# A change to a kernel

A Trainium2 kernel in raw Bass. Each change is traced through the code before it is run; then its result is given, and at the end why.

## The inputs

From the reference program:

~~~python
D_MODEL = 1024
BATCH = 1
SEQ = 2048
DEPTH = 2
DEC_BATCH = 8
DEC_SEQ = 8
PAST_LEN = 16384
PAGE_SIZE = 128
N_EVEN = (DEPTH + 1) // 2
N_ODD = DEPTH // 2
RET_HEADS = 4
RET_DK = 64
RET_DV = 128
RET_CHUNK = 64
RET_ROPE_BASE = 10000.0
RET_Q = RET_HEADS * RET_DK
RET_V = RET_HEADS * RET_DV
RWKV_HEADS = 8
RWKV_N = 64
RWKV_W = RWKV_HEADS * RWKV_N
RWKV_LORA_W = 64
RWKV_LORA_A = 64
RWKV_GN_EPS = 64e-5
SHIFT_W = 3 * RWKV_W + RWKV_LORA_W + RWKV_LORA_A
GDN_HEADS = 8
GDN_DK = 128
GDN_DV = 128
GDN_CONV = 4
GDN_CHUNK = 64
GDN_QK = GDN_HEADS * GDN_DK
GDN_VW = GDN_HEADS * GDN_DV
GDN_QKV = 2 * GDN_QK + GDN_VW
E_IN = 2 * RET_Q + 2 * RET_V + SHIFT_W + RWKV_W
E_MIX = RET_V + RWKV_W
O_IN = GDN_QKV + GDN_VW + 2 * GDN_HEADS
O_MIX = GDN_VW
NORM_EPS = 1e-6
L2_EPS = 1e-12
kernel_name = 'hybrid_retention_rwkv7_gdn_step'
~~~

The reference program's inputs, by name, type and shape:

~~~text
x_prompt: float32 [1, 2048, 1024]
x_sample: float32 [8, 8, 1024]
state_ret: float32 [1, 8, 4, 64, 128]
state_rwkv: float32 [1, 8, 8, 64, 64]
state_shift: float32 [1, 8, 1664]
state_gdn: float32 [1, 8, 8, 128, 128]
state_conv: float32 [1, 8, 3, 3072]
norm_e: float32 [1, 1024]
w_in_e: float32 [1, 1024, 3712]
rwkv_mu: float32 [1, 1664]
rwkv_w0: float32 [1, 512]
rwkv_w2: float32 [1, 64, 512]
rwkv_a0: float32 [1, 512]
rwkv_a2: float32 [1, 64, 512]
rwkv_kk: float32 [1, 512]
rwkv_ka: float32 [1, 512]
rwkv_rk: float32 [1, 8, 64]
rwkv_ln_w: float32 [1, 512]
rwkv_ln_b: float32 [1, 512]
ret_norm_w: float32 [1, 512]
w_out_e: float32 [1, 1024, 1024]
norm_o: float32 [1, 1024]
w_in_o: float32 [1, 1024, 4112]
gdn_conv_w: float32 [1, 4, 3072]
gdn_a_log: float32 [1, 8]
gdn_dt_bias: float32 [1, 8]
gdn_norm_w: float32 [1, 128]
w_out_o: float32 [1, 1024, 1024]
final_norm: float32 [1024]
~~~

## The kernel

This version passes the check below. Parts that the changes do not touch are left out, as marked.

~~~python
import concourse.bass as bass
import numpy as np
# ... lines 3 to 8 stand in the diff
P = 128
D = 1024
KD = D // P
SEQ, DEC_B, DEC_T = 2048, 8, 8
# ... lines 13 to 19 stand in the diff
NORM_EPS, L2_EPS, GN_EPS = 1e-6, 1e-12, 64e-5
RH, RDK, RDV = 4, 64, 128
WH, WN = 8, 64
W = WH * WN
NSH = (3 * W + 128) // P
E_TOK = 2 * RH * RDK + 2 * RH * RDV + W
GH, GD = 8, 128
NQ = 3 * GH
GCONV = 4
HALO = GCONV - 1
# ... lines 30 to 35 stand in the diff
def end_phase(nc, sems):
# ... lines 37 to 59 stand in the diff
        def sb(n, shape):
# ... lines 61 to 82 stand in the diff
        s_tc = sem("xnT_written")
        s_full = [sem(f"slot{j}_full") for j in range(R)]
        s_ca = [sem(f"slot{j}_copied_by_act") for j in range(R)]
        s_cv = [sem(f"slot{j}_copied_by_dve") for j in range(R)]
        s_st = [sem(f"slot{j}_stored") for j in range(R)]
        s_id = sem("ident_ready")
# ... lines 89 to 96 stand in the diff
            nc.gpsimd.memset(eps[:], NORM_EPS)
            nc.gpsimd.memset(ident[:], 0.0)
# ... lines 99 to 129 stand in the diff
                    sp.wait_ge(s_cv[j], use)
                    if kind == "tok":
                        sp.dma_start(tok_out[bass.ds((m * MAC + a) * P, P), b:b + D],
                                     stage[j][:].rearrange("p a c -> p (a c)")).then_inc(s_st[j], 16)
                    elif kind == "rest":
# ... lines 135 to 239 stand in the diff
                    pe.wait_ge(s_ca[j], use)
                    pe.wait_ge(s_cv[j], use)
# ... lines 242 to 263 stand in the diff
            with pe.Fori(0, NM // 2) as i:
                for half in range(2):
                    step(2 * i + half, half, MAC, MAC)
            step(NM, 0, 1, 0)
    end_phase(nc, sems)
def bc(ap, n):
    shape = list(ap.shape)
    return ap.unsqueeze(len(shape)).to_broadcast(shape + [n])
def bc1(ap, n):
    shape = list(ap.shape)
    return ap.unsqueeze(1).to_broadcast([shape[0], n] + shape[1:])
LEVELS = [1 << j for j in range(7)]
def seg_tables(seg):
    t = np.arange(P)
    same = (t[:, None] // seg) == (t[None, :] // seg)
    strict = (same & (t[:, None] < t[None, :])).astype(np.float32)
# ... lines 280 to 288 left out
        for half in range(2):
# ... lines 290 to 301 left out
def first_blocks(dve, nc, IL, TT, lev, done):
# ... lines 303 to 305 left out
    nc.vector.tensor_tensor(TT[:, :, 1, :], IL[:], bc1(lev[:, 0:P], 8), ALU.mult).then_inc(done, 1)
# ... lines 307 to 313 left out
def rotary_table():
    half = RDK // 2
    step = np.arange(half, dtype=np.float32) * (np.float32(1.0) / np.float32(half - 1))
    inv = np.float32(1.0) / (10000.0 ** step.astype(np.float64)).astype(np.float32)
# ... lines 318 to 324 left out
def mix_even_phase(nc, t_in, out):
    ctx = ExitStack()
    sems = []
    with ctx:
        def sb(n, shape):
            return ctx.enter_context(nc.sbuf_tensor(f"me_{n}", shape, F32))
        def sem(n):
            return new_semaphore(nc, sems, f"me_{n}")
        tok = [sb(f"tok{j}", [P, E_TOK]) for j in range(2)]
        sh = [sb(f"sh{j}", [P, NSH, P + 1]) for j in range(2)]
        rot = [sb(f"rot{j}", [P, RDK]) for j in range(2)]
        x_sb = [sb(f"x{j}", [P, D]) for j in range(2)]
        w_out = sb("w_out", [P, KD, D])
# ... lines 338 to 341 left out
        par = sb("par", [P, NSH + 5 * 4])
# ... lines 343 to 345 left out
        ident = lev[:, 7 * P:8 * P]
# ... lines 347 to 366 left out
        xs = sb("xs", [P, NSH, P])
# ... lines 368 to 393 left out
        mix = sb("mix", [P, D])
        mixT = sb("mixT", [P, KD, P])
        last = sb("last", [P, NSH])
        srw = tok[1][:].rearrange("p (b q v) -> p b q v", b=4, q=DEC_B)
        sre = [x_sb[1][:].rearrange("p (q v) -> p q v", q=DEC_B),
               sh[1][:].rearrange("p b c -> p (b c)")[:, 0:D].rearrange("p (q v) -> p q v", q=DEC_B)]
        sh9 = MG[:].rearrange("p h w c -> p (h w c)")[:, 0:NSH * NS + NSH * DEC_B].rearrange(
            "p (b q t) -> p b q t", b=NSH, q=DEC_B)
        shift_in = sb("shift_in", [P, NSH, DEC_B])
# ... lines 403 to 405 left out
        bk = [ctx.enter_context(nc.psum_tensor(f"me_b{j}", [P, 512], F32)) for j in range(8)]
# ... lines 407 to 409 left out
        s_in = [sem(f"tile{j}_loaded") for j in range(2)]
        s_x = [sem(f"x{j}_loaded") for j in range(2)]
        E = {n: sem(n) for n in (
# ... lines 413 to 417 left out
            "mix_turned mixT_written projected h_ready h_stored mid_scaled").split()}
# ... lines 419 to 439 left out
        block = ctx.enter_context(nc.Block())
# ... lines 441 to 455 left out
        def fixed(eng, n):
            return Tile(eng, (n - 1) % 2, (n + 1) // 2, n, n + 1, n - 1, 4 * (n - 1), NL * (n - 1), n == NT)
        def run(eng, prep, main, tail):
            prep(fixed(eng, 1))
            main(None, fixed(eng, 1), fixed(eng, 2))
            with eng.Fori(0, PT // 2 - 1) as i:
# ... lines 462 to 471 left out
        def _(sp):
            def load_in(j, row):
                for dst, src in ((sh[j][:], t_in["ch_e"][:, :, bass.ds(row + (FRONT - 1), P + 1)]),
                                 (tok[j][:], t_in["tok_e"][bass.ds(row, P), :]), (rot[j][:], t_in["rot"][bass.ds(row, P), :])):
                    sp.dma_start(dst, src).then_inc(s_in[j], 16)
            def load_x(j, row):
                sp.dma_start(x_sb[j][:], t_in["x"][bass.ds(row, P), :]).then_inc(s_x[j], 16)
            def store(t, row):
                t.wait("h_ready")
                sp.dma_start(out["h"][bass.ds(row, P), :], x_sb[t.half][:]).then_inc(E["h_stored"], 16)
            load_in(0, 0)
            for dst, src in ((tab, "tab_e"), (lev, "lev"), (pair, "pair"), (seqs, "seqs"), (par, "par_e"),
                             (rows, "rows_e"), (lora, "lora")):
                sp.dma_start(dst[:], t_in[src]).then_inc(s_c, 16)
            load_in(1, P)
            sp.dma_start(w_out[:], t_in["w_out_e"]).then_inc(s_c, 16)
            load_x(0, 0)
            load_x(1, P)
            def step(prev, row):
                for name in ("xs_ready", "gates_ready", "ret_delta_ready"):
                    prev.wait(name)
                load_in(prev.half, row + 2 * P)
                store(prev, row)
                sp.wait_ge(E["h_stored"], prev.n0 * 16)
                load_x(prev.half, row + 2 * P)
# ... lines 497 to 507 left out
            sp.dma_start(out["shift_p"], last[:]).then_inc(s_so, 16)
            sp.wait_ge(E["h_stored"], 16 * PT)
            for dst, src in ((tab[:], "tab_s"), (shift_in[:], "shift_s_in"), (srw, "rwkv_s_in"),
                             (sre[0], "ret_s_in0"), (sre[1], "ret_s_in1")):
                sp.dma_start(dst, t_in[src]).then_inc(s_smp, 16)
# ... lines 513 to 520 left out
            sp.wait_ge(E["h_stored"], 16 * NT)
        @block.gpsimd
        def _(pool):
            def mul(o, a, b):
                return nc.gpsimd.tensor_tensor(o, a, b, ALU.mult)
            def prep(t):
# ... lines 527 to 552 left out
                mul(z[:], z[:], bc(par[:, 29:33], P)).then_inc(E["bonus_in"], 1)
# ... lines 554 to 572 left out
            for n in ("rotated", "k_scaled", "q_scaled", "bonus_in", "ret_mixed"):
                pool.sem_inc(E[n], 1)
# ... lines 575 to 577 left out
            nc.gpsimd.tensor_copy(last[:], sh[1][:, :, P]).then_inc(s_setup2, 1)
            pool.wait_ge(s_smp, 5 * 16)
            pool.wait_ge(s_in[0], (NT + 1) // 2 * N_IN)
# ... lines 581 to 590 left out
        def _(act):
            def A(o, i, f, **kw):
                return nc.scalar.activation(o, i, f, **kw)
            def turned_q_k(t):
# ... lines 595 to 597 left out
                A(qkT[:], heads(bk[0], P), ACT.Copy).then_inc(E["qkT_written"], 1)
            def inputs(t):
# ... lines 600 to 602 left out
                A(tw[64:P, :], xs[64:P, NSH - 1, :], ACT.Copy).then_inc(E["lora_in"], 1)
                t.wait("kk_raw")
                t.before("sums_ready")
                A(sq[:], kkr[:], ACT.Square).then_inc(E["squares_ready"], 1)
# ... lines 607 to 623 left out
            def gates(t):
# ... lines 625 to 627 left out
                A(gth[t.half][:], tok[t.half][:, D:2 * D], ACT.Tanh, scale=0.5).then_inc(E["gates_tanh"], 1)
            def token_major(t):
# ... lines 630 to 635 left out
                A(tokV[j][:], heads(bk[6], WN), ACT.Copy).then_inc(E["tok_written"], 1)
                t.wait("o_ready")
                t.before2("ret_mixed")
                A(osb[j][:], heads(bk[5], RDV), ACT.Copy).then_inc(E["o_copied"], 1)
            def squares(t):
                t.wait("centered")
                A(osq(t), osb[t.half][:], ACT.Square)
                A(yq[:], yb[:], ACT.Square).then_inc(E["y_squared"], 1)
# ... lines 644 to 646 left out
            def turned_mix(t):
# ... lines 648 to 650 left out
                A(mixT[:, 4:8, :], heads(bk[1], P), ACT.Copy).then_inc(E["mixT_written"], 1)
# ... lines 652 to 668 left out
            def main(prev, t, nxt):
                t.wait("first_turned")
                A(TT[:, 0:4, 0, :], heads(bk[2], P), ACT.Copy)
                A(TT[:, 4:8, 0, :], heads(bk[3], P), ACT.Copy).then_inc(E["T_written"], 1)
# ... lines 673 to 695 left out
                A(yb[:], heads(bk[0], WN), ACT.Copy).then_inc(E["y_copied"], 1)
# ... lines 697 to 700 left out
            for n in ("gates_tanh", "qkT_written", "lora_in", "squares_ready", "lora_tanh", "exps_ready", "tok_written",
                      "o_copied", "T_written", "y_copied", "y_squared", "roots_ready", "mixT_written"):
                act.sem_inc(E[n], 1)
# ... lines 704 to 710 left out
        def _(dve):
# ... lines 712 to 727 left out
            def shift(t):
# ... lines 729 to 736 left out
                last_row, row, new, flat = shift_of(t)
# ... lines 738 to 741 left out
            def shifted(t):
                last_row, row, new, flat = shift_of(t)
                tt(new, new, row, AD).then_inc(E["xs_ready"], 1)
                dve.drain()
                t.before("squares_ready")
                tt(kkr[:], xs[:, 4:8, :], bc(par[:, 25:29], P), M).then_inc(E["kk_raw"], 1)
            def gates(t):
                g = gth[t.half]
                t.wait("gates_tanh")
                stt(g[:], g[:], 1.0, tok[t.half][:, D:2 * D], AD, M).then_inc(E["gates_ready"], 1)
# ... lines 752 to 765 left out
            def scaled_k(t):
# ... lines 767 to 770 left out
                tt(kf[:], kf[:], xs[:, 4:8, :], M).then_inc(E["k_ready"], 1)
# ... lines 772 to 868 left out
            def residual(t):
                j = t.half
                dve.wait_ge(s_x[j], t.uses * 16)
# ... lines 872 to 941 left out
            ts(rows[:, 0:W], rows[:, 0:W], 0.5, None, M, ALU.bypass).then_inc(s_setup, 1)
            for n in ("xs_ready", "kk_raw", "gates_ready", "decays_ready", "k_ready", "factors_ready", "mid_scaled",
                      "n2_ready", "att_written", "ret_state_new", "first_T", "rhs_copied", "u_scaled", "wk_state_new",
                      "centered", "stats_ready", "rstd_ready", "mixed", "h_ready"):
                dve.sem_inc(E[n], 1)
# ... lines 947 to 966 left out
            for h in range(RH):
# ... lines 968 to 973 left out
                for c in range(2):
                    part = sre[b][p0:p0 + 64, 4 * c:4 * c + 4, :]
# ... lines 976 to 979 left out
            dve.sem_inc(s_smpout, 1)
        @block.tensor
        def _(pe):
# ... lines 983 to 1058 left out
            def product(t, banks, side, done):
                for k in range(0, 4, 2):
                    for b in (k, k + 1):
                        for h in range(2):
                            p0 = 64 * h
                            last_op = mm(bk[banks[k + h]][:, (b - k) * 256:(b - k + 1) * 256], BK[p0:p0 + 64, side, b, :],
                                         KR[t.half][p0:p0 + 64, b].rearrange("p w c -> p (w c)"))
                            if b > k:
                                last_op.then_inc(done, 1)
# ... lines 1068 to 1202 left out
            for n in ("qk_turned", "lora_ready", "scores_ready", "sums_ready", "turned_ready", "o_ready", "ret_delta_ready",
                      "first_turned", "rhs_ready", "u_ready", "y_ready", "wk_delta_ready", "mix_turned", "projected"):
                pe.sem_inc(E[n], 1)
# ... lines 1206 to 1233 left out
def mix_odd_phase(nc, t_in, out):
    ctx = ExitStack()
    sems = []
    with ctx:
        def sb(n, shape):
            return ctx.enter_context(nc.sbuf_tensor(f"mo_{n}", shape, F32))
        def sem(n):
            return new_semaphore(nc, sems, f"mo_{n}")
        G, H = GH, GH
        CW = P + HALO
        tok = [sb(f"z{j}", [P, D]) for j in range(2)]
# ... lines 1245 to 1249 left out
        ident = lev[:, 7 * P:8 * P]
# ... lines 1251 to 1254 left out
        fin = sb("fin", [P, D])
        alog = sb("alog", [P, 2 * H])
        eps = sb("eps", [P, 1])
# ... lines 1258 to 1275 left out
        R = sb("R", [P, H, GD])
        Wv = sb("Wv", [P, H, GD])
        Wd = sb("Wd", [P, H, GD])
        S = sb("S", [P, H, GD])
# ... lines 1280 to 1286 left out
        pieces = [cin1[:, k * D:(k + 1) * D] for k in range(3)] + [h_sb[1][:], tok[1][:]] + [sb("sg", [P, D])[:]] + [a[1][:].rearrange("p h c -> p (h c)") for a in (o1, tokK)]
# ... lines 1288 to 1305 left out
        s_in = [sem(f"tile{j}_loaded") for j in range(2)]
        s_late = [sem(f"gates_and_h{j}_loaded") for j in range(2)]
# ... lines 1308 to 1372 left out
        def _(sp):
            def load_in(j, row):
                sp.dma_start(cin[j][:], t_in["ch_o"][:, :, bass.ds(row + (FRONT - HALO), CW)]).then_inc(s_in[j], 16)
            def load_late(j, row):
                sp.dma_start(tok[j][:], t_in["tok_o"][bass.ds(row, P), 0:D]).then_inc(s_late[j], 16)
                sp.dma_start(h_sb[j][:], t_in["h"][bass.ds(row, P), :]).then_inc(s_late[j], 16)
            for dst, src in ((ba[:], t_in["tok_o"][:, D:D + 2 * H].rearrange("(n p) c -> p n c", p=P)),
# ... lines 1380 to 1382 left out
                sp.dma_start(dst, src).then_inc(s_c, 16)
            load_in(0, 0)
            load_in(1, P)
            sp.dma_start(w_out[:], t_in["w_out_o"]).then_inc(s_c, 16)
            load_late(0, 0)
            load_late(1, P)
            def store(t, row):
                t.wait("y_ready")
                sp.dma_start(out["y"][bass.ds(row, P), :], h_sb[t.half][:]).then_inc(E["y_stored"], 16)
            def step(prev, conv, row):
                sp.wait_ge(s_conv, conv)
                load_in(prev.half, row + 2 * P)
                store(prev, row)
                sp.wait_ge(E["y_stored"], prev.n0 * 16)
                load_late(prev.half, row + 2 * P)
# ... lines 1398 to 1407 left out
            for h in range(H):
                sp.dma_start(sg[h], t_in["gdn_s_in"][:, h]).then_inc(s_smp, 16)
# ... lines 1410 to 1416 left out
            sp.wait_ge(E["y_stored"], 16 * NT)
        @block.gpsimd
        def _(pool):
# ... lines 1420 to 1453 left out
            for n in ("masked_g", "decays_masked", "values_scaled", "gates_weighted"):
                pool.sem_inc(E[n], 1)
# ... lines 1456 to 1469 left out
            pool.sem_inc(s_lay, 1)
# ... lines 1471 to 1473 left out
        def _(act):
# ... lines 1475 to 1480 left out
            def first_taps(t, k):
# ... lines 1482 to 1487 left out
                for b in range(8 * k, 8 * k + 8):
                    src, dst = window(t, b, 0)
# ... lines 1490 to 1503 left out
            def squares(t):
                act.wait_ge(s_cq, t.three + 2)
                A(th[:, 0:16, :], c[:, 0:16, :], ACT.Square).then_inc(E["squares_ready"], 1)
# ... lines 1507 to 1511 left out
            def keys(t):
# ... lines 1513 to 1516 left out
                A(tokK[j][:, 4:8, :], heads(bk[0], P), ACT.Copy).then_inc(E["keys_written"], 1)
            def values(t):
# ... lines 1519 to 1521 left out
                A(tokV[:, 4:8, :], heads(bk[4], P), ACT.Copy, scale=0.5).then_inc(E["values_written"], 1)
# ... lines 1523 to 1532 left out
            def gates(t):
# ... lines 1534 to 1536 left out
                A(gate[:].rearrange("p h c -> p (h c)"), tok[t.half][:], ACT.Tanh, scale=0.5).then_inc(E["gates_tanh"], 1)
# ... lines 1538 to 1540 left out
            def turned_mix(t):
# ... lines 1542 to 1544 left out
                A(mixT[:, 4:8, :], heads(bk[4], P), ACT.Copy).then_inc(E["mixT_written"], 1)
            def final_root(t):
# ... lines 1547 to 1550 left out
                A(fs[:, 1:2], fs[:, 0:1], ACT.Sqrt, scale=1.0 / D, bias=eps[:]).then_inc(E["h_squared"], 1)
# ... lines 1552 to 1561 left out
            def main(prev, t, nxt):
# ... lines 1563 to 1570 left out
                A(TT[:, 4:8, 0, :], heads(bk[XB[1]], P), ACT.Copy).then_inc(E["T_written"], 1)
# ... lines 1572 to 1603 left out
                A(osq(t)[:], o1[t.half][:], ACT.Square).then_inc(E["o_squared"], 1)
# ... lines 1605 to 1618 left out
            act.sem_inc(s_pro, 1)
# ... lines 1620 to 1625 left out
            act.sem_inc(s_pro, 1)
            for n in ("gates_tanh", "decay_exp", "squares_ready", "roots_ready", "keys_written", "values_written", "qs_scaled", "T_written",
                      "o_squared", "rms_ready", "mixT_written", "h_squared"):
                act.sem_inc(E[n], 1)
# ... lines 1630 to 1635 left out
        def _(dve):
# ... lines 1637 to 1647 left out
            def decay_rows(t):
# ... lines 1649 to 1651 left out
                nc.vector.tensor_copy(gs[t.half][:], gall[:, t.index].rearrange("p a b -> p a b") if isinstance(t.index, int) else
                                      gall[:, bass.ds(t.index, 1)].rearrange("p n a b -> p (n a) b")).then_inc(E["gs_ready"], 1)
            def taps(t, k, which):
# ... lines 1655 to 1659 left out
                for tap in which:
                    for b in range(8 * k, 8 * k + 8):
                        src, dst = window(t, b, tap)
# ... lines 1663 to 1666 left out
            def silu(t, k):
                dve.wait_ge(s_th, t.three + (k + 1))
                part = c[:, 8 * k:8 * k + 8, :]
                stt(part, th[:, 8 * k:8 * k + 8, :], 1.0, part, AD, M).then_inc(s_cq, 1)
            def lengths(t):
                s_ = scales[t.half]
                t.wait("sums_ready")
                ts(s_.ss, bk[2][:, 0:16], 4 * L2_EPS, None, AD, ALU.bypass).then_inc(E["sums_read"], 1)
# ... lines 1675 to 1715 left out
            def gates(t):
                gf = gate[:].rearrange("p h c -> p (h c)")
                t.wait("gates_tanh")
                stt(gf, gf, 1.0, tok[t.half][:], AD, M).then_inc(E["gates_ready"], 1)
# ... lines 1720 to 1749 left out
            def final_norm(t):
# ... lines 1751 to 1754 left out
                stt(hj[:], hj[:], fs[:, 2:3], fin[:], M, M).then_inc(E["y_ready"], 1)
# ... lines 1756 to 1827 left out
            ts(m, y, -1.0, None, M, ALU.bypass)
            ts(gw[:], gw[:], 0.5, None, M, ALU.bypass)
# ... lines 1830 to 1833 left out
            dve.sem_inc(s_pro, 1)
            dve.wait_ge(s_pro, 3)
            ts(y, y, 0.0, None, ALU.max, ALU.bypass)
# ... lines 1837 to 1839 left out
            tt(y, y, bc1(alog[:, 0:H], NT), M)
            dve.drain()
            ts(y, y, -1.0, None, M, ALU.bypass)
# ... lines 1843 to 1846 left out
            dve.sem_inc(s_pro, 1)
            for n in ("gs_ready", "gates_ready", "sums_read", "scales_ready", "first_T", "rhs_ready", "w_ready", "wd_ready", "o_summed",
                      "state_new", "stats_ready", "mixed", "h_ready", "y_ready"):
                dve.sem_inc(E[n], 1)
            dve.wait_ge(s_pro, 6)
            dve.sem_inc(s_pro, 1)
            run(dve, prep, main, tail)
            t = fixed(dve, NT)
# ... lines 1855 to 1868 left out
        def _(pe):
            def mm(o, l, r, start=True, stop=True):
                return nc.tensor.matmul(o, l, r, start=start, stop=stop)
            def turn(o, i):
                return nc.tensor.transpose(o, i, ident)
# ... lines 1874 to 1893 left out
            def products(t):
# ... lines 1895 to 1913 left out
                for which, base, name in ((1, KB, "ks_ready"), (0, QB, "qs_ready")):
                    for h in range(H):
                        o = bk[base[h // 4]][:, h % 4 * P:(h % 4 + 1) * P]
                        if t.sample:
                            last_op = mm(o, gmq[:, h, which, :], ident)
# ... lines 1919 to 1948 left out
            def turn_mix(t):
                t.wait("mixed")
                for k in range(KD):
                    last_op = turn(bk[3 + k // 4][:, k % 4 * P:(k % 4 + 1) * P], mix[:, k * P:(k + 1) * P])
                last_op.then_inc(E["mix_turned"], 1)
            def project(t, quarter):
                q, first = quarter // 2, quarter % 2 * (KD // 2)
                if quarter == 0:
                    t.wait("mixT_written")
                for k in range(first, first + KD // 2):
                    last_op = mm(bk[3 + q][:], mixT[:, k, :], w_out[:, k, q * 512:(q + 1) * 512], start=(k == 0), stop=(k == KD - 1))
# ... lines 1960 to 1967 left out
            def main(prev, t, nxt):
# ... lines 1969 to 1988 left out
                for h in range(H):
                    last_op = mm(bk[3 + h // 4][:, h % 4 * P:(h % 4 + 1) * P], TT[:, h, 1, :], R[:, h, :])
# ... lines 1991 to 2011 left out
            for n in ("diff_ready", "sums_ready", "keys_turned", "values_turned", "ks_ready", "qs_ready", "first_turned", "u_ready", "o_ready",
                      "state_delta_ready", "mix_turned", "projected"):
                pe.sem_inc(E[n], 1)
# ... lines 2015 to 2018 left out
            gp_, gs_ = gall[:, 0:PT, 1, :], gall[:, PT, 1, :]
            for k, at in enumerate((P, 2 * P, 3 * P)):
                mm(bk[k][:, 0:WP], tp[:, at:at + P], gp_)
                mm(bk[k][:, WP:WP + H], tsm[:, at:at + P], gs_)
            last_op = mm(bk[3][:, 0:H * DEC_B], tp[:, 3 * P:4 * P], gseq[:].rearrange("p h q -> p (h q)"))
            last_op.then_inc(s_pro, 1)
            run(pe, prep, main, tail)
            t = fixed(pe, NT)
            prep(t)
            main(None, t, None)
            tail(t)
            for h in range(H):
                pe.wait_ge(s_m, h + 1)
                if h:
                    pe.wait_ge(s_mc, h)
                for q in range(2):
# ... lines 2035 to 2044 stand in the diff
def host_layout(a):
    def per_channel(v):
        return v.reshape(-1, P).T
    def row(v):
        return np.broadcast_to(v[None], (P, v.shape[-1]))
    x = np.zeros((ROWS, D), np.float32)
    x[:SEQ] = a["x_prompt"][0]
    x[SEQ:SEQ + NS] = a["x_sample"].reshape(NS, D)
    we, wo = a["w_in_e"][0], a["w_in_o"][0]
    c0 = 2 * RH * RDK + 2 * RH * RDV
    rs = a["state_ret"][0].transpose(1, 2, 0, 3).reshape(2, P, DEC_B, RDV)
    return dict(
        x=x,
# ... lines 2058 to 2064 stand in the diff
        lora=np.concatenate([a["rwkv_w2"][0], a["rwkv_a2"][0]], 0),
        rwkv_s_in=a["state_rwkv"][0].transpose(1, 3, 0, 2).reshape(4, P, DEC_B, WN).transpose(1, 0, 2, 3),
        ret_s_in0=rs[0], ret_s_in1=rs[1],
        shift_s_in=a["state_shift"][0].reshape(DEC_B, NSH, P).transpose(2, 1, 0),
        cw=a["gdn_conv_w"][0].reshape(GCONV, NQ, P).transpose(2, 0, 1),
        gw=row(a["gdn_norm_w"][0]), alog=row(np.concatenate([a["gdn_a_log"][0], a["gdn_dt_bias"][0]])),
        conv_s_in=a["state_conv"][0].reshape(DEC_B, HALO, NQ, P).transpose(3, 2, 0, 1),
        gdn_s_in=a["state_gdn"][0].transpose(2, 1, 0, 3),
        tab_e=even_tables(P), tab_s=even_tables(DEC_T), tab_op=odd_tables(P), tab_os=odd_tables(DEC_T),
        lev=level_tables(), pair=pair_table(), seqs=seq_table(), rot=rotary_table())
SCRATCH = dict(tok_e=(COLS, E_TOK), ch_e=(P, NSH, FRONT + COLS), tok_o=(COLS, O_TOK), ch_o=(P, NQ, FRONT + COLS), h=(ROWS, D))
OUTS = dict(y=(COLS, D), ret_p=(P, 2, RDV), rwkv_p=(P, 4, WN), shift_p=(P, NSH), gdn_p=(P, GH, GD), conv_p=(P, NQ, HALO),
            ret_s0=(P, DEC_B, RDV), ret_s1=(P, DEC_B, RDV), rwkv_s=(P, 4, DEC_B, WN), shift_s=(P, NSH, DEC_B),
            gdn_s=(P, GH, DEC_B, GD), conv_s=(P, NQ, DEC_B, HALO))
def kernel(**inputs):
    import concourse.bacc as bacc
# ... lines 2081 to 2083 left out
    t_in = {k[3:]: nc.dram_tensor(k, v.shape, F32, kind="ExternalInput").ap() for k, v in arrays.items()}
    t_in.update({k: nc.dram_tensor(f"scratch_{k}", s, F32, kind="Internal").ap() for k, s in SCRATCH.items()})
    out = {k: nc.dram_tensor(f"out_{k}", s, F32, kind="ExternalOutput").ap() for k, s in OUTS.items()}
    build(nc, t_in, out)
# ... lines 2088 to 2090 left out
    return (
        y[:SEQ][None], y[SEQ:SEQ + NS].reshape(DEC_B, DEC_T, D),
        g["ret_p"].transpose(1, 0, 2).reshape(1, 1, RH, RDK, RDV),
        g["rwkv_p"].transpose(1, 0, 2).reshape(WH, WN, WN).transpose(0, 2, 1)[None, None],
        g["shift_p"].T.reshape(1, 1, NSH * P),
        g["gdn_p"].transpose(1, 0, 2)[None, None],
        g["conv_p"].transpose(2, 1, 0).reshape(1, 1, HALO, NQ * P),
        np.stack([g["ret_s0"], g["ret_s1"]]).reshape(RH, RDK, DEC_B, RDV).transpose(2, 0, 1, 3)[None],
        g["rwkv_s"].transpose(1, 0, 2, 3).reshape(WH, WN, DEC_B, WN).transpose(2, 0, 3, 1)[None],
        g["shift_s"].transpose(2, 1, 0).reshape(1, DEC_B, NSH * P),
        g["gdn_s"].transpose(2, 1, 0, 3)[None],
        g["conv_s"].transpose(2, 3, 1, 0).reshape(1, DEC_B, HALO, NQ * P))
~~~

## The check

Each version is built for the chip and then run in the instruction-level simulator with its race detector on. The run must end, and the outputs must be finite and agree with the reference within bounds. A version can fail by a data race, a semaphore race, a deadlock, NaN or inf, wrong values, a read of memory that it has not written, or a refusal by the build. The simulator fills memory that was never written with NaN and refuses most reads of bytes that still belong to an earlier tile. The race detector takes semaphore waits and drains, with what follows from them, as order. Queue order serves between TensorE's matmuls and transposes, except in the row-tile case below; on another engine it does not order a compute instruction's write after an earlier compute instruction's read, whatever the distance. It also counts as data races, when nothing orders them, two engines on one PSUM bank and 32-partition quadrant, reads included; two matmuls from different row tiles of one tiling mode into one bank and quadrant; and two Pool instructions in which different Q7 cores both read or both write the same 16 partitions, the cores being counted from each operand's start partition. A wait on an engine's compute instruction covers its earlier compute instructions. Most reads of SBUF or PSUM bytes last written under another tensor's name are refused, padding included.

## Change 1, to the kernel above

~~~diff
--- before.py
+++ after.py
@@ -3,6 +3,7 @@
 from concourse import mybir
 from contextlib import ExitStack
 F32 = mybir.dt.float32
+F32R = mybir.dt.float32r
 ALU = mybir.AluOpType
 ACT = mybir.ActivationFunctionType
 AXX = mybir.AxisListType.X
@@ -13,7 +14,7 @@
 NS = DEC_B * DEC_T
 PT = SEQ // P
 NT = PT + 1
-MAC = 4
+MAC = 2
 NM = PT // MAC
 ROWS = (NM + 1) * MAC * P
 COLS = NT * P
@@ -30,6 +31,7 @@
 FRONT = 8
 O_TOK = GH * GD + 2 * GH
 PAST = 16384
+RAW = 3
 def new_semaphore(nc, sems, name):
     sems.append(nc.alloc_semaphore(name))
     return sems[-1]
@@ -37,23 +39,25 @@
     nc.all_engine_barrier()
     nc.clear_and_free_semaphores(sems)
     nc.all_engine_barrier()
-def project_phase(nc, name, x, norm_row, w_in, tok_cols, ch_blocks, tok_out, ch_out, zero_rows):
+def split(nc, hi, lo, src):
+    nc.vector.tensor_copy(hi.bitcast(F32R), src)
+    nc.vector.drain()
+    return nc.vector.tensor_tensor(lo.bitcast(F32R), src, hi, ALU.subtract)
+def project_phase(nc, name, x, norm_row, w_in, tok_cols, ch_groups, tok_out, ch_out, first_block, zero_rows=None):
+    ch_blocks = sum(ch_groups)
     cols = tok_cols + ch_blocks * P
     wide = tok_cols // D * D
     rest = tok_cols - wide
-    R = 3
+    R = 2
+    N = MAC * P
     def groups(subs):
-        out = [("tok", s, c) for s in range(subs) for c in range(0, wide, D)]
+        out = [("tok", s, c) for c in range(0, wide, D) for s in range(subs)]
         if rest:
             out.append(("rest", subs, wide))
-        b = 0
-        while b < ch_blocks:
-            n = 2 if b + 2 <= ch_blocks and (b > 0 or ch_blocks % 2) else 1
-            out.append(("ch", b, n))
-            b += n
-        return out
-    USES = len(groups(MAC)) // R
-    assert USES * R == len(groups(MAC))
+        return out + [("ch", sum(ch_groups[:g]), n) for g, n in enumerate(ch_groups)]
+    G = len(groups(MAC))
+    USES = G // R
+    assert USES * R == G and N == 256
     ctx = ExitStack()
     sems = []
     with ctx:
@@ -61,22 +65,26 @@
             return ctx.enter_context(nc.sbuf_tensor(f"{name}_{n}", shape, F32))
         def sem(n):
             return new_semaphore(nc, sems, f"{name}_{n}")
-        w_sb = sb("w", [P, KD, cols])
-        norm_sb = sb("norm", [P, D])
+        w_hi = sb("w_hi", [P, KD, cols])
+        w_lo = sb("w_lo", [P, KD, cols])
+        raw = [sb(f"raw{j}", [P, KD // 2, 512]) for j in range(RAW)]
+        norm_sb = sb("norm", [P, KD])
         ident = sb("ident", [P, P])
+        eps = sb("eps", [P, 1])
+        x_sb = sb("x", [P, D])
+        squares = ctx.enter_context(nc.sbuf_tensor(f"{name}_squares", [P, D], mybir.dt.bfloat16))
+        stat = [sb(f"stat{j}", [P, 4]) for j in range(2)]
+        xnT = [[sb(f"xnT_{part}{j}", [P, KD, MAC * P]) for part in ("hi", "lo")] for j in range(2)]
         zero = sb("zero", [P, NQ * FRONT])
-        eps = sb("eps", [P, 1])
-        x_sb = [sb(f"x{j}", [P, D]) for j in range(2)]
-        xn = [sb(f"xn{j}", [P, D]) for j in range(2)]
-        stat = [sb(f"stat{j}", [P, 4]) for j in range(2)]
-        xnT = [sb(f"xnT{j}", [P, KD, MAC * P]) for j in range(2)]
         stage = [sb(f"stage{j}", [P, 2, 512]) for j in range(R)]
         slot = [ctx.enter_context(nc.psum_tensor(f"{name}_ps{j}", [P, 2, 512], F32)) for j in range(R)]
         turned = ctx.enter_context(nc.psum_tensor(f"{name}_turned", [P, KD, P], F32))
         n_w = (cols + 511) // 512
-        s_w = [sem(f"w{c}_loaded") for c in range(n_w)]
+        pieces = [(c, k) for c in range(n_w) for k in (0, KD // 2)]
+        s_w = [sem(f"raw{j}_loaded") for j in range(RAW)]
+        s_ws = sem("w_split")
         s_norm = sem("norm_loaded")
-        s_x = [sem(f"x{j}_loaded") for j in range(2)]
+        s_x = sem("x_loaded")
         s_rt = sem("root_taken")
         s_xn = sem("xn_ready")
         s_tr = sem("xn_transposed")
@@ -89,8 +97,9 @@
         s_zero = sem("zeros_ready")
         s_zst = sem("zeros_stored")
         block = ctx.enter_context(nc.Block())
-        def w_chunks(c0, c1):
-            return range(c0 // 512, (c1 - 1) // 512 + 1)
+        def behind(s):
+            return (s + 1) * G // MAC - 1
+        n_zero = bool(ch_blocks) + (0 if zero_rows is None else (ROWS - NT * P) // P * (D // P))
         @block.gpsimd
         def _(pool):
             nc.gpsimd.memset(zero[:], 0.0).then_inc(s_zero, 1)
@@ -99,31 +108,35 @@
             pool.drain()
             nc.gpsimd.affine_select(out=ident[:], in_=ident[:], compare_op=ALU.not_equal, fill=1.0, base=0,
                                     pattern=[[-1, P]], channel_multiplier=1).then_inc(s_id, 1)
+            for n, (c, k) in enumerate(pieces):
+                if n >= RAW:
+                    pool.wait_ge(s_ws, n - RAW + 1)
+                a, b = c * 512, min(cols, c * 512 + 512)
+                pool.dma_start(raw[n % RAW][:, :, 0:b - a], w_in[:, k:k + KD // 2, a:b]).then_inc(s_w[n % RAW], 16)
         @block.sync
         def _(sp):
             for j in range(R):
                 sp.sem_inc(s_st[j], 16)
-            sp.dma_start(norm_sb[:], norm_row).then_inc(s_norm, 16)
             for t in range(MAC):
-                if t >= 2:
-                    sp.wait_ge(s_xn, t - 1)
-                sp.dma_start(x_sb[t % 2][:], x[t * P:(t + 1) * P, :]).then_inc(s_x[t % 2], 16)
-                for c in range(t * n_w // MAC, (t + 1) * n_w // MAC):
-                    a, b = c * 512, min(cols, c * 512 + 512)
-                    sp.dma_start(w_sb[:, :, a:b], w_in[:, :, a:b]).then_inc(s_w[c], 16)
+                if t:
+                    sp.wait_ge(s_tr, t + 1)
+                sp.dma_start(x_sb[:], x[t * P:(t + 1) * P, :]).then_inc(s_x, 16)
+                if t == 0:
+                    sp.dma_start(norm_sb[:], norm_row).then_inc(s_norm, 16)
             sp.wait_ge(s_zero, 1)
-            sp.dma_start(ch_out[:, :, 0:FRONT],
-                         zero[:, 0:ch_blocks * FRONT].rearrange("p (b o) -> p b o", o=FRONT)).then_inc(s_zst, 16)
+            if ch_blocks:
+                sp.dma_start(ch_out[:, first_block:first_block + ch_blocks, 0:FRONT],
+                             zero[:, 0:ch_blocks * FRONT].rearrange("p (b o) -> p b o", o=FRONT)).then_inc(s_zst, 16)
             if zero_rows is not None:
                 for r in range(NT * P, ROWS, P):
                     for c in range(0, D, P):
                         sp.dma_start(zero_rows[r:r + P, c:c + P], zero[:, 0:P]).then_inc(s_zst, 16)
             def step(m, subs, next_subs):
                 for g, (kind, a, b) in enumerate(groups(subs)):
-                    if g % 2 == 0 and g // 2 < next_subs:
-                        s = g // 2
-                        sp.wait_ge(s_xn, m * MAC + (MAC + s - 1))
-                        sp.dma_start(x_sb[s % 2][:], x[bass.ds((m * MAC + (MAC + s)) * P, P), :]).then_inc(s_x[s % 2], 16)
+                    for s in range(next_subs):
+                        if g == (0 if s == 0 else behind(s - 1) + 1):
+                            sp.wait_ge(s_tr, m * MAC + (MAC + s + 1))
+                            sp.dma_start(x_sb[:], x[bass.ds((m * MAC + (MAC + s)) * P, P), :]).then_inc(s_x, 16)
                     j = g % R
                     use = m * USES + (g // R + 2)
                     sp.wait_ge(s_ca[j], use)
@@ -135,105 +148,133 @@
                         sp.dma_start(tok_out[bass.ds(m * MAC * P, a * P), b:b + rest].rearrange("(s p) c -> p s c", p=P),
                                      stage[j][:, 0, 0:a * rest].rearrange("p (s c) -> p s c", s=a)).then_inc(s_st[j], 16)
                     else:
-                        sp.dma_start(ch_out[:, a:a + b, bass.ds(m * (MAC * P) + FRONT, subs * P)],
-                                     stage[j][:, 0:b, 0:subs * P]).then_inc(s_st[j], 16)
+                        sp.dma_start(ch_out[:, first_block + a:first_block + a + b, bass.ds(m * (MAC * P) + FRONT, subs * P)],
+                                     stage[j][:].rearrange("p a (b n) -> p (a b) n", n=N)[:, 0:b, 0:subs * P]).then_inc(s_st[j], 16)
             with sp.Fori(0, NM // 2) as i:
                 for half in range(2):
                     step(2 * i + half, MAC, MAC)
             step(NM, 1, 0)
             for j in range(R):
-                last = len([g for g in range(len(groups(1))) if g % R == j])
+                last = len(range(j, len(groups(1)), R))
                 sp.wait_ge(s_st[j], 16 * (NM * USES + last + 1))
-            sp.wait_ge(s_zst, 16 * (1 + (0 if zero_rows is None else (ROWS - NT * P) // P * (D // P))))
+            if n_zero:
+                sp.wait_ge(s_zst, 16 * n_zero)
         def copy_half(eng, copy, done, second, m, subs, g, what):
             kind, a, b = what
             j = g % R
             use = m * USES + (g // R + 1)
             eng.wait_ge(s_full[j], use)
             eng.wait_ge(s_st[j], 16 * use)
-            if kind == "tok" or (kind == "ch" and b == 2):
-                n = 512 if kind == "tok" else subs * P
-                src, dst = slot[j][:, second, 0:n], stage[j][:, second, 0:n]
+            if kind == "tok" or (kind == "ch" and b == 4):
+                src, dst = slot[j][:, second, :], stage[j][:, second, :]
             else:
-                n = subs * P if kind == "ch" else a * rest
+                n = b * N if kind == "ch" else a * rest
                 p0 = second * (P // 2)
                 src, dst = slot[j][p0:p0 + P // 2, 0, 0:n], stage[j][p0:p0 + P // 2, 0, 0:n]
             copy(dst, src).then_inc(done[j], 1)
         def tile_behind(g, next_subs):
-            return g // 3 if g % 3 == 2 and g // 3 < next_subs else None
+            return next((s for s in range(next_subs) if behind(s) == g), None)
         @block.scalar
         def _(act):
             def norm(m, s):
-                t = m * MAC + s
-                act.wait_ge(s_x[s % 2], m * 32 + 16 * (s // 2 + 1))
-                act.wait_ge(s_tr, t + 1)
-                nc.scalar.activation(xn[s % 2][:], x_sb[s % 2][:], ACT.Square,
+                act.wait_ge(s_x, m * (16 * MAC) + 16 * (s + 1))
+                act.wait_ge(s_xn, m * MAC + (s + 1))
+                nc.scalar.activation(squares[:], x_sb[:], ACT.Square,
                                      accum_out=stat[s % 2][:, 0:1])
                 act.drain()
                 nc.scalar.activation(stat[s % 2][:, 1:2], stat[s % 2][:, 0:1], ACT.Sqrt, scale=1.0 / D,
                                      bias=eps[:]).then_inc(s_rt, 1)
-            def write_xnT(m, s, par):
-                act.wait_ge(s_tr, m * MAC + (s + 3))
-                nc.scalar.activation(xnT[par][:, :, s * P:(s + 1) * P], turned[:], ACT.Copy).then_inc(s_tc, 1)
-            def step(m, par, subs, next_subs):
+            def step(m, subs, next_subs):
                 for g, what in enumerate(groups(subs)):
                     copy_half(act, lambda o, i: nc.scalar.activation(o, i, ACT.Copy), s_ca, 0, m, subs, g, what)
-                    s = tile_behind(g, next_subs)
+                    s = tile_behind(g + 1, next_subs)
                     if s is not None:
                         norm(m + 1, s)
-                        write_xnT(m + 1, s, 1 - par)
-            act.sem_inc(s_tc, 1)
             for j in range(R):
                 act.sem_inc(s_ca[j], 1)
             act.wait_ge(s_id, 1)
             for s in range(MAC):
                 norm(0, s)
-                write_xnT(0, s, 0)
             with act.Fori(0, NM // 2) as i:
                 for half in range(2):
-                    step(2 * i + half, half, MAC, MAC)
-            step(NM, 0, 1, 0)
+                    step(2 * i + half, MAC, MAC)
+            step(NM, 1, 0)
         @block.vector
         def _(dve):
+            def write_xnT(m, s, par):
+                dve.wait_ge(s_tr, m * MAC + (s + 2))
+                hi, lo = (part[:, :, s * P:(s + 1) * P] for part in xnT[par])
+                split(nc, hi, lo, turned[:]).then_inc(s_tc, 1)
             def norm(m, s):
                 dve.wait_ge(s_rt, m * MAC + (s + 1))
                 nc.vector.reciprocal(stat[s % 2][:, 2:3], stat[s % 2][:, 1:2])
                 dve.drain()
-                nc.vector.scalar_tensor_tensor(out=xn[s % 2][:], in0=x_sb[s % 2][:], scalar=stat[s % 2][:, 2:3],
-                                               in1=norm_sb[:], op0=ALU.mult, op1=ALU.mult).then_inc(s_xn, 1)
-            def step(m, subs, next_subs):
+                nc.vector.tensor_scalar(x_sb[:], x_sb[:], stat[s % 2][:, 2:3], None, ALU.mult, ALU.bypass).then_inc(s_xn, 1)
+            def split_weights(c):
+                for half in range(2):
+                    n = 2 * c + half
+                    dve.wait_ge(s_w[n % RAW], 16 * (n // RAW + 1))
+                    a, b = c * 512, min(cols, c * 512 + 512)
+                    src = raw[n % RAW]
+                    for k in range(KD // 2):
+                        r = half * (KD // 2) + k
+                        nc.vector.tensor_scalar(w_hi[:, r, a:b].bitcast(F32R), src[:, k, 0:b - a], norm_sb[:, r:r + 1], None,
+                                                ALU.mult, ALU.bypass)
+                    dve.drain()
+                    for k in range(KD // 2):
+                        r = half * (KD // 2) + k
+                        last_op = nc.vector.scalar_tensor_tensor(
+                            out=w_lo[:, r, a:b].bitcast(F32R), in0=src[:, k, 0:b - a], scalar=norm_sb[:, r:r + 1],
+                            in1=w_hi[:, r, a:b], op0=ALU.mult, op1=ALU.subtract)
+                    last_op.then_inc(s_ws, 1)
+            def step(m, par, subs, next_subs, split_from=None):
                 for g, what in enumerate(groups(subs)):
                     copy_half(dve, nc.vector.tensor_copy, s_cv, 1, m, subs, g, what)
+                    if split_from is not None and split_from + g < n_w:
+                        split_weights(split_from + g)
                     s = tile_behind(g, next_subs)
                     if s is not None:
+                        write_xnT(m + 1, s, 1 - par)
+                    s = tile_behind(g + 1, next_subs)
+                    if s is not None:
                         norm(m + 1, s)
+            dve.sem_inc(s_tc, 1)
+            dve.sem_inc(s_xn, 1)
             for j in range(R):
                 dve.sem_inc(s_cv[j], 1)
             dve.wait_ge(s_norm, 16)
             for s in range(MAC):
                 norm(0, s)
-            with dve.Fori(0, NM // 2) as i:
+                write_xnT(0, s, 0)
+            early = 2 if wide else 1
+            for c in range(early):
+                split_weights(c)
+            step(0, 0, MAC, MAC, early)
+            step(1, 1, MAC, MAC)
+            with dve.Fori(1, NM // 2) as i:
                 for half in range(2):
-                    step(2 * i + half, MAC, MAC)
-            step(NM, 1, 0)
+                    step(2 * i + half, half, MAC, MAC)
+            step(NM, 0, 1, 0)
         @block.tensor
         def _(pe):
             def transpose_tile(m, s):
                 t = m * MAC + (s + 1)
-                pe.wait_ge(s_xn, t)
+                pe.wait_ge(s_xn, t + 1)
                 pe.wait_ge(s_tc, t)
                 for k in range(KD):
-                    last = nc.tensor.transpose(turned[:, k, :], xn[s % 2][:, k * P:(k + 1) * P], ident[:])
+                    last = nc.tensor.transpose(turned[:, k, :], x_sb[:, k * P:(k + 1) * P], ident[:])
                 last.then_inc(s_tr, 1)
-            def product(out, lhs, rhs, c0, c1):
-                for c in w_chunks(c0, c1):
-                    pe.wait_ge(s_w[c], 16)
-                for k in range(KD):
-                    last = nc.tensor.matmul(out, lhs(k), rhs(k), start=(k == 0), stop=(k == KD - 1))
+            def product(out, x_of, w_of, c1, x_left):
+                pe.wait_ge(s_ws, 2 * ((c1 - 1) // 512 + 1))
+                for n, (xp, wp) in enumerate(((0, 0), (0, 1), (1, 0))):
+                    for k in range(KD):
+                        xs, ws = x_of(xp, k).bitcast(F32R), w_of(wp, k).bitcast(F32R)
+                        l, r = (xs, ws) if x_left else (ws, xs)
+                        last = nc.tensor.matmul(out, l, r, start=(n == 0 and k == 0), stop=(n == 2 and k == KD - 1))
                 return last
             def step(m, par, subs, next_subs):
                 pe.wait_ge(s_tc, m * MAC + (subs + 1))
-                x_of = xnT[par]
+                x_parts, w_parts = xnT[par], (w_hi, w_lo)
                 for g, (kind, a, b) in enumerate(groups(subs)):
                     j = g % R
                     use = m * USES + (g // R + 1)
@@ -242,22 +283,23 @@
                     if kind == "tok":
                         for h in range(2):
                             c = b + h * 512
-                            last = product(slot[j][:, h, :], lambda k: x_of[:, k, a * P:(a + 1) * P],
-                                           lambda k: w_sb[:, k, c:c + 512], c, c + 512)
+                            last = product(slot[j][:, h, :], lambda p, k: x_parts[p][:, k, a * P:(a + 1) * P],
+                                           lambda p, k: w_parts[p][:, k, c:c + 512], c + 512, True)
                     elif kind == "rest":
                         for s in range(a):
-                            last = product(slot[j][:, 0, s * rest:(s + 1) * rest], lambda k: x_of[:, k, s * P:(s + 1) * P],
-                                           lambda k: w_sb[:, k, b:b + rest], b, b + rest)
+                            last = product(slot[j][:, 0, s * rest:(s + 1) * rest],
+                                           lambda p, k: x_parts[p][:, k, s * P:(s + 1) * P],
+                                           lambda p, k: w_parts[p][:, k, b:b + rest], b + rest, True)
                     else:
                         for h in range(b):
                             c = tok_cols + (a + h) * P
-                            last = product(slot[j][:, h, 0:subs * P], lambda k: w_sb[:, k, c:c + P],
-                                           lambda k: x_of[:, k, 0:subs * P], c, c + P)
+                            last = product(slot[j][:, h // 2, h % 2 * N:(h % 2 + 1) * N], lambda p, k: x_parts[p][:, k, :],
+                                           lambda p, k: w_parts[p][:, k, c:c + P], c + P, False)
                     last.then_inc(s_full[j], 1)
                     s = tile_behind(g, next_subs)
                     if s is not None:
                         transpose_tile(m + 1, s)
-            pe.sem_inc(s_tr, 2)
+            pe.sem_inc(s_tr, 1)
             pe.wait_ge(s_id, 1)
             for s in range(MAC):
                 transpose_tile(0, s)
@@ -2035,10 +2077,18 @@
                     last_op = mm(bk[1 + q][:], tokK[0][:, h, :], Xq[:, 4 * q:4 * q + 4, :].rearrange("p q v -> p (q v)"))
                 last_op.then_inc(s_mu, 1)
     end_phase(nc, sems)
+def project_even(nc, x, norm, w, tok_out, ch_out, zero_rows):
+    project_phase(nc, "pe0", x, norm, w[:, :, 0:E_TOK], E_TOK, (), tok_out, ch_out, 0, zero_rows)
+    project_phase(nc, "pe1", x, norm, w[:, :, E_TOK:], 0, (1, 4, 4, 4), tok_out, ch_out, 0)
+def project_odd(nc, x, norm, w, tok_out, ch_out):
+    first = (4, 2, 2)
+    cut = O_TOK + sum(first) * P
+    project_phase(nc, "po0", x, norm, w[:, :, 0:cut], O_TOK, first, tok_out, ch_out, 0)
+    project_phase(nc, "po1", x, norm, w[:, :, cut:], 0, (4, 4, 4, 4), tok_out, ch_out, sum(first))
 def build(nc, t_in, out):
-    project_phase(nc, "pe", t_in["x"], t_in["norm_e"], t_in["w_in_e"], E_TOK, NSH, t_in["tok_e"], t_in["ch_e"], t_in["h"])
+    project_even(nc, t_in["x"], t_in["norm_e"], t_in["w_in_e"], t_in["tok_e"], t_in["ch_e"], t_in["h"])
     mix_even_phase(nc, t_in, dict(out, h=t_in["h"]))
-    project_phase(nc, "po", t_in["h"], t_in["norm_o"], t_in["w_in_o"], O_TOK, NQ, t_in["tok_o"], t_in["ch_o"], None)
+    project_odd(nc, t_in["h"], t_in["norm_o"], t_in["w_in_o"], t_in["tok_o"], t_in["ch_o"])
     mix_odd_phase(nc, t_in, out)
 def k_major(w):
     return w.reshape(-1, P, w.shape[-1]).transpose(1, 0, 2)
@@ -2058,7 +2108,7 @@
         w_in_e=k_major(np.concatenate([we[:, :c0], we[:, c0 + NSH * P:], we[:, c0:c0 + NSH * P]], 1)),
         w_in_o=k_major(np.concatenate([wo[:, NQ * P:], wo[:, :NQ * P]], 1)),
         w_out_e=k_major(a["w_out_e"][0]), w_out_o=k_major(a["w_out_o"][0]),
-        norm_e=row(a["norm_e"][0]), norm_o=row(a["norm_o"][0]), fin=row(a["final_norm"]),
+        norm_e=per_channel(a["norm_e"][0]), norm_o=per_channel(a["norm_o"][0]), fin=row(a["final_norm"]),
         par_e=np.concatenate([per_channel(a[n][0].reshape(-1)) for n in
                               ("rwkv_mu", "rwkv_w0", "rwkv_a0", "rwkv_ka", "rwkv_kk", "rwkv_rk")], 1),
         rows_e=row(np.concatenate([a["ret_norm_w"][0], a["rwkv_ln_w"][0], a["rwkv_ln_b"][0]])),
~~~

### Trace

1. Hunks, in order.
 - Constants: `F32R` added, `MAC` 4→2 (`NM`=8, `ROWS`=2304), `RAW`=3.
 - `split` and the new `project_phase` header: `R`=2, `N`=256, new `groups`.
 - Buffers: `w_hi`/`w_lo`, `raw`, a single `x_sb`, bf16 `squares`, hi/lo `xnT` pairs. Semaphores: `s_w` per raw slot, `s_ws`, a single `s_x`.
 - `behind`, `n_zero`; Pool loads the weight pieces; SP reloads `x_sb` on `s_tr`.
 - Copies and stores use four channel blocks per slot. ACT loses `write_xnT`; DVE gains it, along with the weight split.
 - PE: three-product matmuls in F32R; channel groups read `x_parts[p][:, k, :]`.
 - `project_even`/`project_odd` call the phase four times; `norm_e`/`norm_o` go per channel.

2. Group counts. `E_TOK` is 512+1024+512=2048. pe0 has 4 tok groups, pe1 has channel groups (1,4,4,4), po0 has 2 tok, 1 rest and 3 ch = 6, and po1 has 4. All divide by R=2, so the assert holds. The final step (subs=1) has 2, 4, 5 and 4 groups.

3. Space. The largest is po0 with cols 1040+1024=2064: two weight tensors of 8·2064·4=66048 bytes are 129 KiB; raw is 24, xnT 32, stage 8, x 4, squares 2, and the rest under 2. About 200.5 KiB is under the roughly 208 usable. PSUM holds two slots of two banks and `turned` of two: six banks.

4. Can the weight split deadlock? In pe0, `early`=2 splits chunks 0 and 1 first, and groups 0 and 1 need `s_ws`≥4. DVE splits chunk 2 after copying group 0 and chunk 3 after group 1; group 2 needs 8, met by then. pe1: group 0 needs chunk 0, group 1 ends at column 640 and needs chunk 1 (split after copy 0), and groups 2 and 3 follow the same way. po0: rest needs chunk 2, group 3 ends at 1552 (chunk 3), and group 5 ends at 2064 (chunk 4, split after copy 2). Pool's `pool.wait_ge(s_ws, n - RAW + 1)` frees raw slots in the same piece order. No cycle.

5. Weight split ordering. The `w_hi` writes are followed by `dve.drain()` before `in1=w_hi`. `last_op.then_inc(s_ws, 1)` covers the earlier reads of raw. Each raw slot has its own load semaphore with one load in flight.

6. Is the single `x_sb` reused too soon? `pe.sem_inc(s_tr, 1)` makes tile T leave `s_tr`=T+2. The reload of tile 1 waits for 2, which is tile 0 transposed. In step m, tile 2m+2+s waits for 2m+3+s, which is the previous tile transposed. PE waits `s_xn`≥T+2 before reading tile T, and the initial increment gives exactly that. ACT's Square finishes before DVE scales in place, through `act.drain()` and `s_rt`. ACT's wait on `s_xn` also guards `stat`. These hold.

7. Step pacing. With G=4, `behind` is 1 and 3. SP loads at g=0 and 2, ACT and DVE normalise after copying groups 0 and 2, PE transposes after groups 1 and 3, and DVE writes xnT after copying groups 1 and 3. Each prerequisite lies earlier in its queue, so nothing stalls.

8. `turned` and `xnT` in full steps. Tile T leaves `s_tc`=T+2 (initial increment, then the `lo` write). PE transposes tile T only at `s_tc`≥T+1. Step m with subs=2 waits for 2m+3, which covers tiles 2m and 2m+1. DVE's write to the other buffer follows a transpose queued after the previous step's matmuls, and the Trainium skill's page on TensorE states that matmuls complete in program order. Full steps are sound.

9. Operands. `tensor_tensor` in `split` has one PSUM input, `turned`, and one in SBUF. F32R matmul operands are written through an F32R bitcast. Channel outputs are 256 columns at offset 0 or 256 inside one 512-word bank. ACT and DVE take separate banks, or separate 64-partition halves for one or two blocks and for rest. No collision appears here.

10. Does the last step, subs=1, still wait for all it reads? The old read was `x_of[:, k, 0:subs * P]`. The new channel read is `x_parts[p][:, k, :]`, all 256 columns. The wait is still `pe.wait_ge(s_tc, m * MAC + (subs + 1))`: for m=8, 16+2=18. Tile 16 brings `s_tc` to 18 and tile 17 brings it to 19. Step 7 runs with `next_subs`=MAC, so tile 17 is indeed written to columns 128:256 of `xnT[0]`, the buffer step 8 reads with par 0. The `s_tc` wait leaves that write out.

11. Could the slot waits close it? In pe1, step 8, group 0 has `use`=17: `s_cv[0]`≥17 is met by DVE's copy of step 7's group 2. Group 1 needs `s_cv[1]`≥17, met by the copy of group 3. In DVE's queue, `copy_half` for g=3 comes before `write_xnT(8, 1, 0)`, so neither wait covers it. `s_ca` comes from ACT, whose copies do not wait for that write. `s_ws` was complete long before. PE's transpose of tile 17 precedes the DVE write and orders nothing after it. So group 0's matmuls read columns 128:256, hi and lo, while DVE may be writing them. Group 2 needs `s_cv[0]`≥18, from a copy after the write, so it is ordered.

12. Other phases. pe0 has no channel groups, and its tok reads take only tile 16. In po0 the first channel group is g=2 with `use`=26, met by a final-step copy after the write, so it is ordered. po1 repeats the pe1 fault. The store drops the extra columns, so the finished values would not show the overlap, but the access itself remains unordered.

13. The new space, deadlock order and operand placement hold as traced. The certain fault on the printed lines is the 256-column read in pe1's last step, with `s_tc` waited only to 18 while DVE's write brings 19. The race detector should report PE's read of `xnT[0]` against DVE's write. The remaining doubt is a builder rule on F32R operands.

Verdict before the run: it fails with a data race (chance of passing: 5 in 100).

### Result

The version failed with a data race.

~~~text
RaceCondition: Single-core race (core 0)
WRITE(pe1_xnT_hi0) without proper synchronization with prior op READ(pe1_xnT_hi0) which is PE instruction #4425, but this WRITE is only synchronized with PE instructions through #4416.
Prior Instruction I-2609 :  PE Matmult out=[dt.float32@pe1_ps0_set:[[1024, 128], [1, 256]]] in=[dt.float32r@pe1_xnT_hi0_set:[[2048, 128], [1, 256]], dt.float32r@pe1_w_lo_set:[[13312, 128], [1, 128]]] start_tensor_calc=False stop_tensor_calc=False tile_size=(128, 128) tile_position=(0, 0) 
Current Instruction I-1811 : DVE TensorCopy wait:S[pe1_xn_transposed]>=R[DVE_tmp_1808] out=[dt.float32r@pe1_xnT_hi0_set+128:[[2048, 128], [256, 8], [1, 128]]] in=[dt.float32@pe1_turned_set:[[1024, 128], [1, 1024]]] 
~~~

## Trying a fix

Steps 10 and 11 found it: PE #4425 is the first `w_lo` matmul of pe1's last step, DVE's I-1811 writes tile 17 at +128, and #4416 is that tile's last transpose. Waiting for 19 orders the 256-column read, in po1 too.

~~~diff
--- before.py
+++ after.py
@@ -274,5 +274,5 @@
                 return last
             def step(m, par, subs, next_subs):
-                pe.wait_ge(s_tc, m * MAC + (subs + 1))
+                pe.wait_ge(s_tc, m * MAC + (MAC + 1))
                 x_parts, w_parts = xnT[par], (w_hi, w_lo)
                 for g, (kind, a, b) in enumerate(groups(subs)):
~~~

Full steps keep their count; at m=8 the wait becomes 19, which the `lo` write of tile 17 supplies and which also covers the `hi` write. That write needs only transposes queued in step 7, so no deadlock follows. Space and operands are unchanged. The remaining risk is a fault in po0, po1 or the mix phases, or an F32R value error, that this early race hid. Chance of passing: 87 in 100.

The patched version passed the check.

The run confirms that the one-line patch removes the reported race and that nothing behind it fails the check; the patched version was not run on a chip. It cures the fault. It gives up overlap in the last step, where pe0's groups and po0's first groups read tile 16 alone and yet wait for tile 17. Narrowing the channel matmul's read and output to `subs * P` was another place; no run tested it.

## Why change 1 failed

The rule that decides the case comes from the check: only waits and drains, with what follows from them, order two engines. Before the change the channel read stopped at `0:subs * P`, 128 columns in the last step, which a count of `subs + 1` covered.

By the code the chip's results would be unharmed. `xs` is the moving operand, so columns 128:256 feed only output columns that the store's `0:subs * P` drops.

The trace in hindsight. Steps 10 and 11 decided it, and they hold: the wait count, and the slot waits that fail to cover groups 0 and 1. Recounted and holding as well: pe1's `use`=17, po0's `use`=26, the 199 KiB of large buffers plus just over 1 KiB of small ones, and six PSUM banks.

Step 12's repeat in po1 was not reached by the failing run; the patched line serves every phase, and the patched version passes with it. Step 13's doubt about F32R operands is settled: the patched version keeps the same operands and passes.

To carry over. When a change widens a read from the part in use to a whole buffer, recount the wait for every writer of the added columns, above all in a short last step whose wait still counts only the parts in use.
